# A change to a kernel

A Trainium2 kernel in raw Bass. Each change is traced through the code before it is run; then its result is given, and at the end why.

## The inputs

From the reference program:

~~~python
D_MODEL = 1024
BATCH = 1
SEQ = 256
DEPTH = 2
GRID_W = 64
CTX_LEN = 256
D_MIX = 1024
HEAD_DIM = 64
EPS = 1e-6
A_GROUPS = 4
A_WIDTH = A_GROUPS * HEAD_DIM
CHUNK = 128
B_HEADS = 8
B_KV_HEADS = 2
B_GROUP = B_HEADS // B_KV_HEADS
B_WIDTH = B_HEADS * HEAD_DIM
B_KV_WIDTH = B_KV_HEADS * HEAD_DIM
Q_BLOCK = 128
ATTN_SCALE = HEAD_DIM ** -0.5
ROPE_THETA = 10000.0
HALF_ROT = HEAD_DIM // 2
ROPE_FREQS = HALF_ROT // 2
C_HEADS = 4
C_WIDTH = C_HEADS * HEAD_DIM
M_CHUNK = 128
F_BIAS_LO = 3.0
F_BIAS_HI = 6.0
SPLIT_SIZES = (A_WIDTH, A_WIDTH, A_WIDTH,
               B_WIDTH, B_KV_WIDTH, B_KV_WIDTH, B_WIDTH,
               C_WIDTH, C_WIDTH, C_WIDTH, C_WIDTH, C_WIDTH, 4 * C_HEADS)
D_IN = 3 * A_WIDTH + 2 * B_WIDTH + 2 * B_KV_WIDTH + 5 * C_WIDTH + 4 * C_HEADS
N_MIXERS = 2
N_A_LAYERS = (DEPTH + 1) // 2
N_B_LAYERS = DEPTH // 2
ATTN_SCALE_2 = HEAD_DIM ** -0.5
A_DILATED = ((128, 1), (512, 4), (2048, 16))
A_N_GROUPS = 3
B_HEADS_2 = D_MODEL // HEAD_DIM
def setup_inputs(seed=0):
    out = dict(first_inputs(seed))
    for name, value in second_inputs(seed + 1).items():
        if name != "x":
            out[name + "_2"] = value
    return out
def setup_inputs(seed=0):
    import zlib
    import numpy as np
    out = dict(_drawn_inputs(seed))
    spreads = {}
    factors = {'b_ada': 4.506,
     'g_norm': 5.502,
     'b_s': 8.0,
     'g_q': 8.0,
     'g_k': 8.0,
     'g_head': 8.0,
     'norm_mix_2': 8.0,
     'norm_ffn_2': 4.813,
     'rel_bias_2': 4.696,
     'a_q_norm_2': 8.0,
     'a_k_norm_2': 8.0,
     'b_f_bias_2': 8.0,
     'b_q_norm_2': 8.0,
     'b_k_norm_2': 8.0,
     'router_group_b_2': 7.751,
     'router_expert_b_2': 8.0}
    for name, (base, spread) in spreads.items():
        noise = np.random.default_rng([zlib.crc32(name.encode()), seed]).standard_normal(out[name].shape)
        drawn = base * np.exp(spread * noise) if base else spread * noise
        out[name] = __import__('jax').numpy.asarray(drawn.astype(out[name].dtype))
    for name, factor in factors.items():
        out[name] = (out[name] * factor).astype(out[name].dtype)
    return out
~~~

## The kernel

This version passes the check below. Parts that the changes do not touch are left out, as marked.

~~~python
from contextlib import ExitStack
import numpy as np
import concourse.bass as bass
from concourse import mybir
F32 = mybir.dt.float32
ALU = mybir.AluOpType
ACT = mybir.ActivationFunctionType
AX = mybir.AxisListType
D = 1024
KB = D // 128
T = 4
LAT = (2, 3)
# ... lines 13 to 19 stand in the diff
RING = 6
SLOT = 2048
GELU = 0.7978845608028654
N_EXP = 16
# ... lines 24 to 27 left out
NVA = 80
K_ID, K_J, K_U, K_L, K_MU, K_ML, K_ONE, K_COS, K_SIN, K_W4, K_EPS = 0, 128, 256, 384, 512, 640, 768, 896, 1024, 1152, 1156
NK = 1157
HANKEL = 384
DILATION = ((128, 1), (512, 4), (2048, 16))
def attention_jobs_block1(layer):
    return [(t, h) for t in (range(T) if layer == 0 else LAT) for h in range(8)]
def ring_items():
    items = []
    def chunk(kind, layer, lo, hi):
        for half in range(2):
            items.append((kind, layer, lo, hi, half))
    for c in range(6):
        chunk("ada", 0, c * 512, c * 512 + 512)
# ... lines 42 to 54 left out
    for half in range(2):
# ... lines 56 to 71 left out
def build(nc, A, out, stop=None):
    es = ExitStack()
    with es:
# ... lines 75 to 79 left out
        Pf = sb("P", T * D_IN)
        P = Pf.rearrange("p (t d) -> p t d", t=T)
        Qf = sb("Q", 5120)
# ... lines 83 to 86 left out
        acc = sb("acc", 4 * 512).rearrange("p (a s n) -> p a s n", a=2, s=2)
        GR = sb("GR", 2 * D).rearrange("p (s d) -> p s d", s=2)
        GF = GR[:, 1, :]
        K = sb("K", NK)
        VA, VB, VD = sb("VA", NVA), sb("VB", 48), sb("VD", 96)
        vrows = Qf[:, 4000:4384]
        silu_c = sb("silu_c", 24)
        M1 = sb("M1", 96).rearrange("p (l s j) -> p l s j", l=2, s=2)
        M2 = sb("M2", 96).rearrange("p (l j) -> p l j", l=2)
        A1 = sb("A1", 32).rearrange("p (l s j) -> p l s j", l=2, s=2)
        A2 = sb("A2", 32).rearrange("p (l s j) -> p l s j", l=2, s=2)
        GQK = sb("GQK", 2 * 128).rearrange("p (l d) -> p l d", l=2)
        GH = sb("GH", 512).rearrange("p (l d) -> p l d", l=2)
        BG = sb("BG", 32).rearrange("p (l d) -> p l d", l=2)
        G2 = sb("G2", 4 * 64).rearrange("p (a d) -> p a d", a=4)
# ... lines 102 to 104 left out
        RELB = sb("RELB", 48, rows=33)
        WS = sb("WS", 2 * 4 * 128).rearrange("p (l g q) -> p l g q", l=2, g=4)
        Ef = sb("E", 2 * 768)
        E = Ef.rearrange("p (a n) -> p a n", a=2)
# ... lines 109 to 115 left out
        ps = es.enter_context(nc.psum_tensor("ps", [128, 4096], F32))[:, :]
        hankel = nc.dram_tensor("hankel", [3, 48, HANKEL], F32).ap()
        def bank(b, lo=0, hi=512):
            return ps[:, b * 512 + lo:b * 512 + hi]
        ident = K[:, K_ID:K_ID + 128]
# ... lines 121 to 137 left out
        gtmp = sm(64)
        lnm, lnv = sm(16), sm(16)
        sem = {}
        def S(name):
            if name not in sem:
                sem[name] = es.enter_context(nc.semaphore(name))
            return sem[name]
# ... lines 145 to 147 left out
            items = items[:stop[1]]
        for name in ("const_in", "rows_in", "x_in", "oh_in", "chain_dve", "chain_act", "pe_freed", "dve_freed",
                     "vec_T", "vec_cols", "silu_e", "silu_done", "ada_sums", "ada_cols", "mods_done",
                     "sq_sum", "xs", "xs_T", "xt_act", "xt_dve", "proj", "evict", "a2d", "d2a", "p2d", "d2p",
# ... lines 152 to 158 stand in the diff
                self.n = {}
            def up(self, name, k=1):
                self.n[name] = self.n.get(name, 0) + k
                return self.n[name]
# ... lines 163 to 165 left out
        for it in items:
            flat += [it + (pair, part) for pair in range(N_EXP // 2) for part in range(6)] if it[0] == "moe" else [it]
        index = {}
        for n, it in enumerate(flat):
            index[it] = n
        def slot(n):
            return ring[:, (n % RING) * SLOT:(n % RING + 1) * SLOT]
        def item_ready(eng, n):
            eng.wait_ge(full[n % RING], 16 * fills[n])
        fills, per_slot = [], [0] * RING
        for n, it in enumerate(flat):
            per_slot[n % RING] += 2 if it[0] == "moe" and it[3] < 4 else 1
            fills.append(per_slot[n % RING])
        def dma_item(sp, n):
            it = flat[n]
            s = full[n % RING]
            if it[0] == "bwf":
                src = A["b_w_in_2"][0, :, 3072:3088].rearrange("(k p) n -> p k n", p=128)
                dst = slot(n)[:, 0:KB * 16].rearrange("p (k n) -> p k n", k=KB)
            else:
                kind, layer, lo, hi, half = it
                w = A[{"ada": "w_ada", "ada2": "w_ada_2", "win": "w_in", "wout": "w_out", "awin": "a_w_in_2",
                       "awout": "a_w_out_2", "bwin": "b_w_in_2", "bwout": "b_w_out_2"}[kind]]
                src = w[layer, half * 512:half * 512 + 512, lo:hi].rearrange("(k p) n -> p k n", p=128)
                dst = slot(n)[:, 0:4 * (hi - lo)].rearrange("p (k n) -> p k n", k=4)
            sp.dma_start(dst, src).then_inc(s, 16)
# ... lines 192 to 197 stand in the diff
                continue
            first = len(it) < 5 or it[4] == 0
            if kind == "win":
                if first:
                    units += T if it[1] == 0 or CTX_LAST[CHUNKS.index(it[2:4])] else 2
            elif kind in ("awin", "bwin", "bwf"):
                if first:
                    units += 2
            elif kind in ("wout", "awout", "bwout"):
                if first:
                    if it[2] == 0:
                        units += 18 if kind == "wout" else 8
                    outs += T if kind == "wout" and it[1] == 0 else 2
                released.append(("outp", outs))
                continue
            else:
                _, layer, pair, part = it
                released.append(("moe_gu", 32 * layer + 4 * pair + (2, 2, 4, 4)[part]) if part < 4 else
                                ("moe_y", 16 * layer + 2 * pair + part - 3))
                continue
            released.append(("proj", units))
        def used(n):
            name, value = released[n]
# ... lines 221 to 223 left out
        def _(sp):
            n = 0
            while n < len(flat):
# ... lines 227 to 233 left out
                def pair_items(pair, free):
                    for part in range(6):
                        m = first + part
                        free(part)
                        if part < 4:
                            d4 = slot(m).rearrange("p (k w n) -> p k w n", k=4, w=2)
                            lo = (part % 2) * 512
                            for w, name in enumerate(("w_gate_2", "w_up_2")):
                                src = A[name][layer, bass.ds(pair * 2 + part // 2, 1), lo:lo + 512, :]
                                sp.dma_start(d4[:, :, w, :], src.rearrange("e (k p) n -> p (e k) n", p=128)
                                             ).then_inc(full[m % RING], 16)
                        else:
                            src = A["w_down_2"][layer, bass.ds(pair * 2 + part - 4, 1)]
                            sp.dma_start(slot(m).rearrange("p (k n) -> p k n", k=2),
                                         src.rearrange("e (k p) n -> p (e k) n", p=128)).then_inc(full[m % RING], 16)
# ... lines 249 to 256 left out
            for t in LAT:
                sp.dma_start(out[0, (t - 2) * 128:(t - 1) * 128, :], X[:, t, :]).then_inc(S("out_done"), 16)
            sp.wait_ge(S("out_done"), 32)
# ... lines 260 to 287 left out
        def pool_block2(pool):
            pool.wait_ge(S("x_done"), 2)
            for pair in range(8):
                if pair >= 3:
                    pool.wait_ge(S("scores"), JOBS_BLOCK1 + 4 * (pair - 2))
                for g in range(3):
                    base = hankel[g, 16 * g + 2 * pair:16 * g + 2 * pair + 2, :]
                    src = bass.AP(tensor=base.tensor, offset=base.offset, ap=[[1, 128], [HANKEL, 2], [1, 256]])
                    pool.dma_start(HB[:, pair % 3, :, g, :], src).then_inc(S(f"hk_in_{pair % 3}"), 16)
        def act_block2(act, c, link, norm, evict, from_dve, rstd_small, attention, gate_rows_out, s_):
            def qkv(chunks):
                waiting = []
                s = 0
                def transposed():
                    dst, t, slot_ = waiting.pop()
                    act.wait_ge(S("p2a"), c.up("p2a"))
                    s_.activation(dst[:, :, 128 * t:128 * t + 128],
                                  bank(4 + slot_).rearrange("p (a n) -> p a n", a=4), ACT.Copy).then_inc(S("a2p"), 1)
                for kind, _, dst in chunks:
                    for t in range(2):
# ... lines 308 to 318 left out
                        if kind != "v":
                            waiting.append((dst, t, s))
# ... lines 321 to 325 left out
            def moe(i, done):
# ... lines 327 to 329 left out
                for n in (8, 2):
                    from_dve()
                    s_.activation(R[:, 48:48 + n], R[:, 48:48 + n], ACT.Exp).then_inc(S("a2d"), 1)
                with act.Fori(0, N_EXP // 2) as it:
                    for u in range(4):
                        act.wait_ge(S("moe_gu"), it * 4 + (32 * i + u + 1))
                        s_.activation(Ef[:, 256 * u:256 * u + 256], bank(u, 0, 256), ACT.Tanh, scale=0.5
                                      ).then_inc(S("moe_exp"), 1)
                    for u in range(4):
                        act.wait_ge(S("moe_T"), it * 4 + (32 * i + u + 1))
# ... lines 340 to 358 left out
            s_.activation(BB[:, 0:32], BB[:, 0:32], ACT.Ln, bias=ones[:, 0:1]).then_inc(S("a2d"), 1)
# ... lines 360 to 365 left out
        def dve_block2(dve, c, link, to, tt, ts, from_act, from_pe, ada, ada_cols, mods, norm, attention, out_proj, v):
# ... lines 367 to 391 left out
            def moe(i):
# ... lines 393 to 432 left out
                with dve.Fori(0, N_EXP // 2) as it:
                    k = 0
                    def chained(ins):
                        nonlocal k
                        k += 1
                        ins.then_inc(S("moe_dve"), 1)
                        dve.wait_ge(S("moe_dve"), it * steps + (8 * steps * i + k))
                    for e in range(2):
                        chained(v.tensor_copy(GC[:, 2 * e:2 * e + 2], GT[:, bass.ds(it * 4 + 2 * e, 2)]))
                        for t in range(2):
                            u = 2 * e + t
                            dve.wait_ge(S("moe_exp"), it * 4 + (32 * i + u + 1))
# ... lines 445 to 460 left out
            for half in range(2):
                def adas(n):
                    if n % 3 == 2:
                        ch = 2 * (3 * half + n // 3)
# ... lines 465 to 488 left out
            to("d2p", v.tensor_copy(NCUM, bank(6, 0, 256)[0:16, :]))
# ... lines 490 to 496 left out
        def pe_block2(pe, c, mm, tp, ada, norm, unit, project, from_dve, attention, gate_rows, out_proj, gate_sets):
            gate_sets[0] = 1
            def qkv(kind_, l, chunks, after=None):
                waiting = []
                s = 0
                def transposes():
                    slot_ = waiting.pop()
                    from_dve()
                    if c.up("qk") > 2:
                        pe.wait_ge(S("a2p"), c.at("a2p") - 1)
# ... lines 507 to 509 left out
                    ins.then_inc(S("p2a"), 1)
                    c.up("a2p")
                for n, (kind, lo, _) in enumerate(chunks):
                    its = [index[(kind_, l, lo, lo + 512, h)] for h in range(2)]
                    for t in LAT:
# ... lines 515 to 517 left out
                        if kind != "v":
                            waiting.append(s)
# ... lines 520 to 523 left out
                pe.wait_ge(S("a2p"), c.at("a2p"))
# ... lines 525 to 529 left out
            def moe(i):
# ... lines 531 to 542 left out
                with pe.Fori(0, N_EXP // 2) as it:
# ... lines 544 to 556 left out
                    for e in range(2):
                        for t in range(2):
                            u = 2 * e + t
                            pe.wait_ge(S("moe_hid"), it * 4 + (32 * i + u + 1))
# ... lines 561 to 565 left out
                        for t in range(2):
                            u = 2 * e + t
                            pe.wait_ge(S("moe_hT"), it * 4 + (32 * i + u + 1))
# ... lines 569 to 576 left out
            pe.wait_ge(S("mods_done"), 3)
# ... lines 578 to 612 left out
            mm(bank(6, 128, 256)[0:16, :], LF[:, 16:32], tri[0], start=False, stop=True).then_inc(S("p2d"), 1)
# ... lines 614 to 631 left out
        XS = Pf[:, 0:T * D].rearrange("p (t d) -> p t d", t=T)
        KD = PTf[:, 0:1024].rearrange("p (t a n) -> p t a n", t=T, a=2)
# ... lines 634 to 638 left out
        def _(pool):
            nc.gpsimd.memset(RELB[32:33, :], NEG).then_inc(S("chain_pool"), 1)
            pool.dma_start(RELB[0:32, :], A["rel_bias_2"]).then_inc(S("rel_in"), 16)
            pool.wait_ge(S("hk_sb"), 1)
            pool.dma_start(hankel.rearrange("g c j -> c g j"),
                           Qf[0:48, 0:3 * HANKEL].rearrange("c (g j) -> c g j", g=3)).then_inc(S("hk_out"), 16)
# ... lines 645 to 648 left out
        def _(act):
            c = Count()
            s_ = nc.scalar
            def link(ins):
                ins.then_inc(S("chain_act"), 1)
# ... lines 654 to 664 stand in the diff
                src = A[name]
                if name == "b_s":
                    src = src.rearrange("l g p -> (l g) p")
                elif len(src.shape) == 1:
                    src = src.rearrange("(k p) -> k p", p=128)
                else:
                    src = src.rearrange("l (k p) -> (l k) p", p=128)
# ... lines 672 to 677 stand in the diff
            act.dma_start(Pf[0:33, 5000:5000 + 3 * HANKEL], A["bucket_onehot"]).then_inc(S("oh_in"), 16)
            for l in range(2):
                load(GQK[:, l, 0:64], b128(A["g_q"][l]))
                load(GQK[:, l, 64:128], b128(A["g_k"][l]))
                load(GH[:, l, :], b128(A["g_head"][l]))
                load(BG[:, l, :], b128(A["b_gates"][l]))
                load(RB[:, l, 0:4], b128(A["router_group_b_2"][l]))
                load(RB[:, l, 4:20], b128(A["router_expert_b_2"][l]))
                load(RW[:, l, :, 0:4], A["router_group_w_2"][l].rearrange("(k p) n -> p k n", p=128))
                load(RW[:, l, :, 4:20], A["router_expert_w_2"][l].rearrange("(k p) n -> p k n", p=128))
                load(WS[:, l], A["w_s"][l].rearrange("g p q -> p g q"))
# ... lines 689 to 697 stand in the diff
                    link(ins)
# ... lines 699 to 709 stand in the diff
                        lo, hi = (256, 512) if s == 0 else (0, 256)
                        ins = s_.activation(XT[:, k, lo:hi], bank(k, lo, hi), ACT.Identity,
                                            scale=scale(s)[:, k:k + 1], bias=shift(s)[:, k:k + 1])
                    ins.then_inc(S("xt_act"), 1)
            def evict(dst, src):
                u = c.up("evict") - 1
                act.wait_ge(S("proj"), u + 1)
                s_.activation(dst, src(bank(u % 4)), ACT.Copy).then_inc(S("evict"), 1)
            def from_dve():
                act.wait_ge(S("d2a"), c.up("d2a"))
            def tanh(dst, src, scale=0.5):
                s_.activation(dst, src, ACT.Tanh, scale=scale).then_inc(S("a2d"), 1)
            def rstd_small(dst, src, n):
                from_dve()
                link(s_.activation(dst, src, ACT.Ln, scale=1.0 / n, bias=eps))
                s_.activation(dst, dst, ACT.Exp, scale=-0.5).then_inc(S("a2d"), 1)
            def silu_part(lo, hi, tiles, w):
                from_dve()
                n = len(tiles)
                tanh(w[:, 0:n * (hi - lo)].rearrange("p (t n) -> p t n", t=n),
                     P[:, tiles[0]:tiles[0] + n, lo:hi])
            def gelu_part(tiles):
# ... lines 732 to 734 left out
            def post(l, ci, L):
                if ci == 0:
                    from_dve()
                    link(s_.activation(BB[:, 0:32], BB[:, 0:32], ACT.Exp, scale=-1.0))
                    s_.activation(BB[:, 0:32], BB[:, 0:32], ACT.Ln, bias=ones[:, 0:1]).then_inc(S("a2d"), 1)
                    silu_part(CZ, CZ + 256, L, Ef)
                elif ci == 2:
                    rstd_small(hr, hs, HD)
                    silu_part(AZ, AZ + 256, L, Ef)
                elif ci == 3:
                    for t in range(0, len(L), 2):
                        gelu_part(L[t:t + 2])
                    rstd_small(lnv, lnv, HD)
                elif ci == 5:
                    silu_part(CO, CO + 256, L, Ef)
                elif ci == 6:
                    for t in range(0, len(L), 2):
                        silu_part(BZ, BZ + 512, L[t:t + 2], Ef)
            def attention(jobs):
                J = len(jobs)
                for step in range(J + 1):
                    if step < J:
# ... lines 757 to 761 left out
                        s_.activation(E[:, j % 2, 0:w], ps[:, 1024 * (j % 2):1024 * (j % 2) + w], ACT.Exp,
# ... lines 763 to 765 left out
                    if j >= 0:
                        c.up("jobs")
                        nb = jobs[j]
                        if nb > 1:
# ... lines 770 to 773 left out
                            s_.activation(PT[:, j % 2, a * 128:nb * 128], bank(5, 0, (nb - a) * 128), ACT.Copy
                                          ).then_inc(S("pt_act"), 1)
            def block1(l):
                L = list(range(T)) if l == 0 else list(LAT)
                if l == 0:
                    act.wait_ge(S("x_in"), 16 * T)
                    act.wait_ge(S("const_in"), 16)
                    act.wait_ge(S("hk_ps"), 3)
# ... lines 782 to 795 stand in the diff
                    pass
                for a in range(4):
                    evict(QT[:, a, L[0] * 128:512], lambda b: b[:, L[0] * 128:512])
                for a in range(2):
                    evict(KT[:, a, :], lambda b: b)
# ... lines 801 to 806 stand in the diff
                    if q % 4 >= 2 or l == 0:
                        from_dve()
                        s_.activation(ZM[:, q, :], ZM[:, q, :], ACT.Exp).then_inc(S("a2d"), 1)
                attention([2 if t < 2 else 4 for t, _ in attention_jobs_block1(l)])
                for j in range(4):
                    for d in range(2):
                        if j >= 2 or l == 0:
                            act.wait_ge(S("p2a"), c.up("p2a"))
                            s_.activation(E[:, d, 0:512], bank(4 + d), ACT.Copy).then_inc(S("a2p"), 1)
# ... lines 816 to 819 left out
            def gate_rows_out(n):
                for s in range(n):
                    act.wait_ge(S("gate_rows"), c.up("gate_rows"))
                    s_.activation(GR[:, s, :], ps[:, 2048 + 1024 * s:3072 + 1024 * s], ACT.Copy
# ... lines 824 to 832 left out
            for t in LAT:
                s_.activation(X[:, t, :], X[:, t, :], ACT.Identity, scale=rstd[:, t:t + 1]).then_inc(S("xs"), 1)
            if stop is not None and stop[0] < 3:
                return
            act_block2(act, c, link, norm, evict, from_dve, rstd_small, attention, gate_rows_out, s_)
        @block.vector
        def _(dve):
            c = Count()
            v = nc.vector
            def link(ins):
                ins.then_inc(S("chain_dve"), 1)
                dve.wait_ge(S("chain_dve"), c.up("chain_dve"))
            def to(name, ins):
                ins.then_inc(S(name), 1)
                dve.wait_ge(S(name), c.up(name))
            def tt(out_, a, b, op):
                return v.tensor_tensor(out_, a, b, op)
            def ts(out_, a, s1, s2=None, op0=ALU.mult, op1=ALU.add):
                return v.tensor_scalar(out_, a, s1, s2, op0, op1) if s2 is not None else \
                    v.tensor_scalar(out_, a, s1, None, op0)
# ... lines 853 to 855 left out
                dve.wait_ge(S("p2d"), c.up("p2d"))
            link(v.memset(hs, 1.0))
            dve.wait_ge(S("const_in"), 16)
            dve.wait_ge(S("vec_T"), 1)
# ... lines 860 to 880 stand in the diff
                    item_ready(dve, n)
                    w = slot(n).rearrange("p (k n) -> p k n", k=4)
# ... lines 883 to 889 stand in the diff
                                ins = v.scalar_tensor_tensor(o, w[:, kk, :], sc, o, ALU.mult, ALU.add)
                            if (kk, s) != (3, len(sides) - 1):
                                link(ins)
                    to("dve_freed", ins)
                ada_cols()
                pending.append((kind, l, ch, a))
            def ada_cols():
                if pending:
                    kind, l, ch, a = pending.pop()
                    dve.wait_ge(S("ada_cols"), a + 1)
                    src = bank(6 + a % 2, 0, 8).rearrange("p (s j) -> p s j", s=2)
                    if kind == "ada":
                        link(tt(M1[:, l, :, 4 * ch:4 * ch + 4], src,
                                rows(VB[:, l * 24 + 4 * ch:l * 24 + 4 * ch + 4], 2), ALU.add))
                    else:
                        link(tt(M2[:, l, 4 * ch:4 * ch + 4], src[:, 0, :],
                                VD[:, l * 48 + 4 * ch:l * 48 + 4 * ch + 4], ALU.add))
            def mods(kind, l):
                ada_cols()
                if kind == "ada":
                    for s in range(2):
                        ins = v.scalar_tensor_tensor(A1[:, l, s, :], M1[:, l, s, 8:16], 1.0,
                                                     VA[:, VG + 8 * l:VG + 8 * l + 8], ALU.add, ALU.mult)
                        if s == 0:
                            link(ins)
                else:
                    for s, (at, col) in enumerate(((VNM, 8), (VNF, 32))):
                        ins = v.scalar_tensor_tensor(A2[:, l, s, :], M2[:, l, col:col + 8], 1.0,
                                                     VA[:, at + 8 * l:at + 8 * l + 8], ALU.add, ALU.mult)
                        if s == 0:
                            link(ins)
                to("mods_done", ins)
            def norm(tiles, scale, shift):
                for k in range(1, KB, 2):
                    dve.wait_ge(S("xs_T"), c.up("xs_T", 2))
                    for s in ((0, 1) if len(tiles) == 4 else (0,)):
                        lo, hi = (256, 512) if s == 0 else (0, 256)
                        ins = v.tensor_scalar(XT[:, k, lo:hi], bank(k, lo, hi), scale(s)[:, k:k + 1],
                                              shift(s)[:, k:k + 1], ALU.mult, ALU.add)
                    ins.then_inc(S("xt_dve"), 1)
# ... lines 930 to 1010 left out
            def post(l, ci, L):
                if ci == 0:
                    gates(l)
                    silu_part(CZ, CZ + 256, L, Ef)
                elif ci == 2:
                    qk_norm(l)
                    silu_part(AZ, AZ + 256, L, Ef)
                elif ci == 3:
                    for t in range(0, len(L), 2):
                        gelu_part(L[t:t + 2])
                    layer_norm_v(L)
                elif ci == 5:
                    link(ts(P[:, :, CK:CV], P[:, :, CK:CV], 0.125))
                    for t in range(T):
                        link(v.tensor_copy(VX[:, t, :, 0:64], P[:, t, CV:CO].rearrange("p (h d) -> p h d", h=4)))
                        link(v.memset(VX[:, t, :, 64:65], 1.0))
                    silu_part(CO, CO + 256, L, Ef, sigmoid=True)
                elif ci == 6:
                    for t in range(0, len(L), 2):
                        silu_part(BZ, BZ + 512, L[t:t + 2], Ef)
            def attention(jobs, outs):
                J = len(jobs)
                for step in range(J + 2):
# ... lines 1034 to 1045 left out
                    if j >= 0:
                        link(v.reciprocal(rinv[:, j % 4:j % 4 + 1], rsum[:, j % 4:j % 4 + 1]))
                        dve.wait_ge(S("pv"), c.up("pv"))
                        to("attn_out", v.tensor_scalar(outs[j], bank(6 + j % 2, 0, 64), rinv[:, j % 4:j % 4 + 1],
                                                       None, ALU.mult))
            def out_proj(tiles, side):
                dve.wait_ge(S("gate_rows_sb"), c.up("gate_rows_sb", len(set(side(t) for t in tiles))))
                for n in range(2):
                    for t in tiles:
# ... lines 1055 to 1057 left out
                        to("outp_used", tt(Ef[:, 0:512], bank(u % 4), GR[:, side(t), n * 512:n * 512 + 512], ALU.mult))
                        ins = tt(x, x, Ef[:, 0:512], ALU.add)
                        if (n, t) != (1, tiles[-1]):
                            link(ins)
                to("x_done", ins)
            def block1(l):
                L = list(range(T)) if l == 0 else list(LAT)
                norm(range(T), lambda s: A1[:, l, s, :], lambda s: M1[:, l, s, 0:8])
                for k, (lo, hi) in enumerate(CHUNKS):
                    if l == 0 and k < 6:
                        ada("ada", 1, k)
                    elif l == 1 and k < 6:
# ... lines 1070 to 1079 stand in the diff
                from_pe()
                to("d2p", v.tensor_copy(Ef[:, 0:512], bank(4)))
                n = len(L)
                from_pe()
                for g in range(4):
                    src = ps[:, 5 * 512 + g * 256:5 * 512 + g * 256 + 64 * n].rearrange("p (t d) -> p t d", t=n)
                    u = P[:, L[0]:L[0] + n, AU + 64 * g:AU + 64 * g + 64]
                    link(v.scalar_tensor_tensor(u, src, VA[:, VBS + 4 * l + g:VBS + 4 * l + g + 1], u,
# ... lines 1088 to 1093 stand in the diff
                    emit = q % 4 >= 2 or l == 0
                    if emit:
                        z4 = ZM[:, q, :].rearrange("p (h s) -> p h s", h=4)
                        link(tt(z4, src, rows(mask[q // 4], 4), ALU.add))
                    to("d2p", v.reduce_max(ZA[:, 4 * q:4 * q + 4], src, AX.X))
# ... lines 1099 to 1115 left out
                to("d2a", ts(expm, expm, -1.0))
# ... lines 1117 to 1150 left out
            def mlstm(l):
                link(v.memset(ST, 0.0))
                for j in range(4):
# ... lines 1154 to 1157 left out
                            to("d2p", tt(VW[:, d], VX[:, tile_of(j, d)], bc(wk[:, 4 * q:4 * q + 4], 65), ALU.mult))
# ... lines 1159 to 1184 left out
                    if j < 3:
                        for d in range(2):
                            q = 4 * d + j
                            for h in range(4):
                                pr, r = h // 2, slice(64 * (h % 2), 64 * (h % 2) + 64)
                                st = ST4[r, d, pr, :]
                                ins = v.scalar_tensor_tensor(st, st, decay[r, 4 * q + h:4 * q + h + 1],
                                                             bank(6 + d, 260 + 65 * pr, 325 + 65 * pr)[r, :], ALU.mult, ALU.add)
# ... lines 1193 to 1201 stand in the diff
            if stop is not None and stop[0] < 2:
                return
            block1(1)
            dve.wait_ge(S("xs"), 10)
            dve.wait_ge(S("gf_in"), 16)
            ins = tt(X[:, 2:4, :], X[:, 2:4, :], rows(GF, 2), ALU.mult)
            to("x_done", ins)
            if stop is not None and stop[0] < 3:
                return
            dve_block2(dve, c, link, to, tt, ts, from_act, from_pe, ada, ada_cols, mods, norm, attention, out_proj, v)
        @block.tensor
        def _(pe):
            c = Count()
            mm = nc.tensor.matmul
            def tp(o, i):
# ... lines 1217 to 1250 stand in the diff
                    pe.wait_ge(S("evict"), u - 3)
                fill(bank(u % 4)).then_inc(S("proj"), 1)
            def project(b, t, its, lo, hi, width, kk=4):
                for half, n in enumerate(its):
                    item_ready(pe, n)
                    w = slot(n)[:, 0:kk * width].rearrange("p (k n) -> p k n", k=kk)
                    for k in range(kk):
                        ins = mm(b[:, 0:hi - lo], XT[:, half * kk + k, 128 * t:128 * t + 128], w[:, k, lo:hi],
                                 start=(half == 0 and k == 0), stop=(half == len(its) - 1 and k == kk - 1))
                return ins
            def from_dve(n=1):
                pe.wait_ge(S("d2p"), c.up("d2p", n))
            def attention(jobs, scores, values):
# ... lines 1264 to 1271 left out
                for step in range(J + 2):
# ... lines 1273 to 1287 left out
                    if j >= 0:
# ... lines 1289 to 1291 left out
                        for b in range(jobs[j]):
                            ins = mm(bank(6 + j % 2, 0, 64), PT[:, j % 2, 128 * b:128 * b + 128], values(j, b),
# ... lines 1294 to 1296 left out
            def gate_rows(cols):
                for s, col in enumerate(cols):
                    for k in range(KB):
                        ins = mm(ps[:, 2048 + 1024 * s + 128 * k:2048 + 1024 * s + 128 * k + 128],
                                 col[:, k:k + 1].to_broadcast([128, 128]), ident, start=True, stop=True)
                    ins.then_inc(S("gate_rows"), 1)
            def out_proj(kind, l, tiles):
                pe.wait_ge(S("evict"), c.at("proj"))
                for n in range(2):
                    its = [index[(kind, l, n * 512, n * 512 + 512, h)] for h in range(2)]
                    for t in tiles:
# ... lines 1308 to 1310 left out
                        project(bank(u % 4), t, its, 0, 512, 512).then_inc(S("outp"), 1)
                outp0[0] = c.at("outp")
            outp0, gate_sets = [0], [0]
            def block1(l):
# ... lines 1315 to 1321 stand in the diff
                        r = (lo, hi) if (l == 0 or t >= 2) else CTX_LAST[k]
                        if r:
                            unit(lambda b: project(b, t, its, r[0] - lo, r[1] - lo, hi - lo))
                    if k < 6:
                        if l == 0:
                            ada(2)
                        else:
                            ada(1)
                            ada(1)
                from_dve()
                pe.wait_ge(S("mods_done"), l + 2)
                for d in range(2):
                    mm(bank(7, 16 * d, 16 * d + 16), tri[d], LF[:, 16 * d:16 * d + 16], start=True, stop=True)
                mm(bank(7, 32, 64), ones, LF, start=True, stop=True).then_inc(S("p2d"), 1)
                for a in range(4):
                    unit(lambda b: [tp(b[:, 128 * t:128 * t + 128], P[:, t, BQ + 128 * a:BQ + 128 * a + 128]) for t in L][-1])
                for a in range(2):
                    unit(lambda b: [tp(b[:, 128 * t:128 * t + 128],
                                       KD[:, t, a, :]) for t in range(T)][-1])
                for col in (CQ, CK):
                    for a in range(2):
                        unit(lambda b: [tp(b[:, 128 * t:128 * t + 128], P[:, t, col + 128 * a:col + 128 * a + 128]) for t in L][-1])
# ... lines 1344 to 1369 left out
                for j in range(4):
# ... lines 1371 to 1383 left out
                    if j < 3:
                        from_dve(2)
                        for d in range(2):
                            t = tile_of(j, d)
                            for h in range(4):
                                ins = mm(bank(6 + d, 260 + 65 * (h // 2), 325 + 65 * (h // 2))[hr_[h], :],
                                         P[:, t, CK + 64 * h:CK + 64 * h + 64], VW[:, d, h, :], start=True, stop=True)
                            ins.then_inc(S("p2d"), 1)
                    if emit:
                        for d in range(2):
# ... lines 1394 to 1397 left out
                            ins.then_inc(S("p2a"), 1)
                            for h in range(4):
                                mm(bank(2 * d + h % 2, 65 * (h // 2), 65 * (h // 2) + 65), MQT[hr_[h], h // 2, 128 * t:128 * t + 128],
                                   ST4[hr_[h], d, h // 2, :], start=True, stop=True)
                        for d in range(2):
                            t = tile_of(j, d)
                            pe.wait_ge(S("a2p"), c.up("a2p"))
                            for h in range(4):
                                ins = mm(bank(6 + d, 65 * h, 65 * h + 65), E[:, d, 128 * h:128 * h + 128],
                                         VX[:, t, h, :], start=True, stop=True)
                            ins.then_inc(S("p2d"), 1)
                from_dve()
                for kb in range(8):
                    unit(lambda b: [tp(b[:, 128 * t:128 * t + 128], P[:, t, YB[kb]:YB[kb] + 128]) for t in L][-1])
# ... lines 1412 to 1419 stand in the diff
            if stop is not None and stop[0] < 2:
                return
            block1(1)
            if stop is not None and stop[0] < 3:
                return
            pe_block2(pe, c, mm, tp, ada, norm, unit, project, from_dve, attention, gate_rows, out_proj, gate_sets)
def constants():
# ... lines 1427 to 1436 left out
    for t in range(2):
        s = 128 * t + i
        for half, at in ((0, s // 64), (1, s % 64)):
            angle = at.astype(np.float32)[:, None] * freqs
            lo = K_COS + 64 * t + 32 * half
# ... lines 1442 to 1459 left out
def program(arrays, stop=None):
    from concourse import bacc
    nc = bacc.Bacc("TRN2", target_bir_lowering=False, num_devices=1)
    A = {n: nc.dram_tensor("in_" + n, a.shape, F32, kind="ExternalInput").ap() for n, a in arrays.items()}
# ... lines 1464 to 1473 left out
~~~

## The check

Each version is built for the chip and then run in the instruction-level simulator with its race detector on. The run must end, and the outputs must be finite and agree with the reference within bounds. A version can fail by a data race, a semaphore race, a deadlock, NaN or inf, wrong values, a read of memory that it has not written, or a refusal by the build. The simulator fills memory that was never written with NaN and refuses most reads of bytes that still belong to an earlier tile.

## Change 1, to the kernel above

~~~diff
--- before.py
+++ after.py
@@ -13,7 +13,7 @@
 HD = 64
 EPS = 1e-6
 NEG = -1e30
-NROWS = 32
+NROWS = 23
 X_DONE = 7
 D_IN = 3344
 AU, AV, AZ, BQ, BK, BV, BZ, CQ, CK, CV, CO, CZ, CG = 0, 256, 512, 768, 1280, 1408, 1536, 2048, 2304, 2560, 2816, 3072, 3328
@@ -152,7 +152,7 @@
                      "p2a", "a2p", "x_done", "scores", "nmax_s", "probs", "probs_T", "pt_dve", "pt_act", "pv",
                      "attn_out", "gate_rows", "gate_rows_sb", "yT", "yT_act", "yT_dve", "outp", "hk_ps", "hk_sb", "hk_out", "hk_in",
                      "hk_used", "moe_gu", "moe_exp", "moe_hid", "moe_T", "moe_hT", "moe_y", "moe_free_pe", "moe_gcol",
-                     "out_done", "chain_pool", "gf_in", "rel_in", "hk_in_0", "hk_in_1", "hk_in_2", "moe_dve"):
+                     "out_done", "chain_pool", "gf_in", "rel_in", "hk_in_0", "hk_in_1", "hk_in_2", "moe_dve", "vec_in", "ada_pe_freed"):
             S(name)
         class Count:
             def __init__(self):
@@ -192,6 +192,9 @@
         released, units, outs, dve_items = [], 0, 0, 0
         for n, it in enumerate(flat):
             kind = it[0]
+            if kind == "ada" and it[1] == 0 and it[2] // 512 % 2 == 1:
+                released.append(("ada_pe_freed", it[2] // 1024 + 1) if it[4] == 0 else ("p2a", it[2] // 1024 + 1))
+                continue
             if kind in ("ada", "ada2"):
                 dve_items += 1
                 released.append(("dve_freed", dve_items))
@@ -654,11 +657,10 @@
                 act.wait_ge(S("chain_act"), c.up("chain_act"))
             def b128(ap):
                 return ap.partition_broadcast(128)
-            act.dma_start(K, A["consts"]).then_inc(S("const_in"), 16)
             n = 0
             def load(dst, src):
                 nonlocal n
-                act.dma_start(dst, src).then_inc(S("rows_in"), 16)
+                act.dma_start(dst, src).then_inc(S("rows_in" if n >= 9 else "vec_in"), 16)
                 n += 1
             for name, at in (("c", VC), ("c_ctx", VCC), ("c_2", VC2), ("g_norm", VG), ("norm_mix_2", VNM),
                              ("norm_ffn_2", VNF), ("b_s", VBS)):
@@ -672,6 +674,7 @@
                 load(vrows[at:at + src.shape[0], 0:128], src)
             load(vrows[0:48, 128:256], A["b_ada"].rearrange("l (k p) -> (l k) p", p=128))
             load(vrows[0:96, 256:384], A["b_ada_2"].rearrange("l (k p) -> (l k) p", p=128))
+            act.dma_start(K, A["consts"]).then_inc(S("const_in"), 16)
             for t in range(T):
                 act.dma_start(X[:, t, :], A["ctx" if t < 2 else "x"][0, (t % 2) * 128:(t % 2) * 128 + 128, :]
                               ).then_inc(S("x_in"), 16)
@@ -689,9 +692,14 @@
             for a, name in enumerate(("a_q_norm_2", "a_k_norm_2", "b_q_norm_2", "b_k_norm_2")):
                 load(G2[:, a, :], b128(A[name][0]))
             load(FB, b128(A["b_f_bias_2"][0]))
-            assert n == NROWS, n
+            assert n == NROWS + 9, n
             act.wait_ge(S("vec_cols"), 1)
             s_.activation(silu_c, VA[:, 0:24], ACT.Tanh, scale=0.5).then_inc(S("silu_e"), 1)
+            def ada_rows():
+                for i in range(3):
+                    act.wait_ge(S("p2a"), c.up("p2a"))
+                    s_.activation(Ef[0:2, 512 * i:512 * i + 512], bank(4 + i % 2)[0:2, :], ACT.Copy
+                                  ).then_inc(S("a2p"), 1)
             def rstd_of(tiles, scratch):
                 for t in tiles:
                     ins = s_.activation(scratch[t], X[:, t, :], ACT.Square, accum_out=ss[:, t:t + 1])
@@ -699,11 +707,15 @@
                 a, b = tiles[0], tiles[-1] + 1
                 link(s_.activation(rstd[:, a:b], ss[:, a:b], ACT.Ln, scale=1.0 / D, bias=eps))
                 link(s_.activation(rstd[:, a:b], rstd[:, a:b], ACT.Exp, scale=-0.5))
-            def norm(tiles, scale, shift):
+            def norm(tiles, scale, shift, mods=0):
                 rstd_of(tiles, {t: XS[:, t, :] for t in tiles})
                 for t in tiles:
                     s_.activation(XS[:, t, :], X[:, t, :], ACT.Identity, scale=rstd[:, t:t + 1]
                                   ).then_inc(S("xs"), 1)
+                if mods == 1:
+                    ada_rows()
+                if mods:
+                    act.wait_ge(S("mods_done"), mods)
                 for k in range(0, KB, 2):
                     act.wait_ge(S("xs_T"), c.up("xs_T", 2) - 1)
                     for s in ((0, 1) if len(tiles) == 4 else (0,)):
@@ -782,14 +794,14 @@
                 else:
                     act.wait_ge(S("x_done"), l)
                     act.dma_start(GF, b128(A["g_final"])).then_inc(S("gf_in"), 16)
-                act.wait_ge(S("mods_done"), l + 1)
-                norm(range(T), lambda s: A1[:, l, s, :], lambda s: M1[:, l, s, 0:8])
+                norm(range(T), lambda s: A1[:, l, s, :], lambda s: M1[:, l, s, 0:8], mods=l + 1)
                 for k, (lo, hi) in enumerate(CHUNKS):
                     for t in range(T):
                         rng = (lo, hi) if (t >= 2 or l == 0) else CTX_LAST[k]
                         if rng:
                             evict(P[:, t, rng[0]:rng[1]], lambda b, r=rng: b[:, 0:r[1] - r[0]])
-                    post(l, k, L)
+                    if k < 6:
+                        post(l, k, L)
                 if l == 0:
                     act.wait_ge(S("hk_out"), 16)
                 else:
@@ -801,6 +813,7 @@
                 for m in (MQT, MKT):
                     for a in range(2):
                         evict(m[:, a, L[0] * 128:512], lambda b: b[:, L[0] * 128:512])
+                post(l, 6, L)
                 from_dve()
                 s_.activation(args, args, ACT.Exp).then_inc(S("a2d"), 1)
                 for q in range(8):
@@ -860,21 +873,12 @@
             link(v.tensor_copy(VA, bank(6, 0, NVA)))
             link(v.tensor_copy(VB, bank(6, 80, 128)))
             to("vec_cols", v.tensor_copy(VD, bank(6, 128, 224)))
-            dve.wait_ge(S("rows_in"), 16 * NROWS)
-            link(ts(GQK[:, :, 0:64], GQK[:, :, 0:64], 0.125))
-            link(ts(G2[:, 0:4:2, :], G2[:, 0:4:2, :], 0.125))
             dve.wait_ge(S("silu_e"), 1)
             link(ts(silu_c, silu_c, 0.5, 0.5))
-            link(tt(silu_c, silu_c, VA[:, 0:24], ALU.mult))
-            for g in range(3):
-                dve.wait_ge(S("hk_ps"), g + 1)
-                ins = v.tensor_copy(Qf[0:48, g * HANKEL:(g + 1) * HANKEL], bank(g, 0, HANKEL)[0:48, :])
-                if g < 2:
-                    link(ins)
-            to("hk_sb", ins)
+            to("silu_done", tt(silu_c, silu_c, VA[:, 0:24], ALU.mult))
             pending = []
             def ada(kind, l, ch):
-                a = c.up("ada") - 1
+                a, b_ = c.up("ada") - 1, c.up("ada_dve") % 2
                 sides = ((0, 0), (1, 8)) if kind == "ada" else ((0, 16),)
                 for half in range(2):
                     n = index[(kind, l, ch * 512, ch * 512 + 512, half)]
@@ -883,7 +887,7 @@
                     for kk in range(4):
                         k = half * 4 + kk
                         for s, col in sides:
-                            o, sc = acc[:, a % 2, s, :], silu_c[:, col + k:col + k + 1]
+                            o, sc = acc[:, b_, s, :], silu_c[:, col + k:col + k + 1]
                             if k == 0:
                                 ins = v.tensor_scalar(o, w[:, kk, :], sc, None, ALU.mult)
                             else:
@@ -1070,10 +1074,12 @@
                         ada("ada2", 0, 2 * k)
                         ada("ada2", 0, 2 * k + 1)
                     units = 4 if (l == 0 or CTX_LAST[k]) else 2
+                    if k == 6:
+                        mods("ada" if l == 0 else "ada2", 1 - l)
+                        to("d2p", v.memset(gtmp[:, 0:1], 0.0))
                     dve.wait_ge(S("evict"), c.up("evict", units))
-                    post(l, k, L)
-                mods("ada" if l == 0 else "ada2", 1 - l)
-                to("d2p", v.memset(gtmp[:, 0:1], 0.0))
+                    if k < 6:
+                        post(l, k, L)
                 from_pe()
                 link(v.tensor_copy(BB, bank(7, 0, 64)))
                 to("d2p", tt(Z, LI, BB[:, 0:32], ALU.subtract))
@@ -1088,6 +1094,7 @@
                                                 ALU.add, ALU.mult))
                 y = P[:, L[0]:L[0] + n, AU:AV]
                 link(tt(y, y, P[:, L[0]:L[0] + n, AZ:BQ], ALU.mult))
+                post(l, 6, L)
                 for q in range(8):
                     from_pe()
                     src = bank((4, 7)[q % 2]).rearrange("p (h s) -> p h s", h=4)
@@ -1193,9 +1200,20 @@
                                 if (d, h) != (1, 3):
                                     link(ins)
                         to("d2p", ins)
-            for ch in range(6):
+            for ch in range(0, 6, 2):
                 ada("ada", 0, ch)
+                ada_cols()
+                pending.append(("ada", 0, ch + 1, c.up("ada") - 1))
             mods("ada", 0)
+            for g in range(3):
+                dve.wait_ge(S("hk_ps"), g + 1)
+                ins = v.tensor_copy(Qf[0:48, g * HANKEL:(g + 1) * HANKEL], bank(g, 0, HANKEL)[0:48, :])
+                if g < 2:
+                    link(ins)
+            to("hk_sb", ins)
+            dve.wait_ge(S("rows_in"), 16 * NROWS)
+            link(ts(GQK[:, :, 0:64], GQK[:, :, 0:64], 0.125))
+            link(ts(G2[:, 0:4:2, :], G2[:, 0:4:2, :], 0.125))
             if stop is not None and stop[0] < 1:
                 return
             block1(0)
@@ -1217,34 +1235,47 @@
                 n = i.shape[0]
                 return nc.tensor.transpose(o, i, ident[0:n, 0:n])
             pe.wait_ge(S("const_in"), 16)
-            pe.wait_ge(S("rows_in"), 16 * NROWS)
+            pe.wait_ge(S("vec_in"), 16 * 9)
             tp(bank(6, 0, 80), vrows[0:80, 0:128])
             tp(bank(6, 80, 128), vrows[0:48, 128:256])
             tp(bank(6, 128, 224), vrows[0:96, 256:384]).then_inc(S("vec_T"), 1)
-            pe.wait_ge(S("oh_in"), 16)
-            pe.wait_ge(S("rel_in"), 16)
-            pe.wait_ge(S("chain_pool"), 1)
-            for g in range(3):
-                mm(bank(g, 0, HANKEL)[0:48, :], RELB[0:33, :], Pf[0:33, 5000 + g * HANKEL:5000 + (g + 1) * HANKEL],
-                   start=True, stop=True).then_inc(S("hk_ps"), 1)
             pe.wait_ge(S("vec_cols"), 1)
             def ada(sides):
-                a = c.up("ada") - 1
-                pe.wait_ge(S("dve_freed"), 2 * (a + 1))
+                a, n = c.up("ada") - 1, c.up("ada_dve")
+                pe.wait_ge(S("dve_freed"), 2 * n)
                 for s in range(sides):
                     for j in range(4):
-                        ins = mm(bank(6 + a % 2, 4 * s + j, 4 * s + j + 1), acc[:, a % 2, s, 128 * j:128 * j + 128],
+                        ins = mm(bank(6 + a % 2, 4 * s + j, 4 * s + j + 1), acc[:, n % 2, s, 128 * j:128 * j + 128],
                                  ones[:, 0:1], start=True, stop=True)
                 ins.then_inc(S("ada_cols"), 1)
-            def norm(tiles):
-                for k in range(KB):
+            def ada_rows(ch):
+                for half in range(2):
+                    n = index[("ada", 0, 512 * ch, 512 * ch + 512, half)]
+                    item_ready(pe, n)
+                    w = slot(n).rearrange("p (k n) -> p k n", k=4)
+                    for k in range(4):
+                        ins = mm(bank(4 + (ch // 2) % 2)[0:2, :], silu_c[:, 4 * half + k:4 * half + k + 9:8], w[:, k, :],
+                                 start=(half == 0 and k == 0), stop=(half == 1 and k == 3))
+                    if half == 0:
+                        ins.then_inc(S("ada_pe_freed"), 1)
+                ins.then_inc(S("p2a"), 1)
+            def ada_row_cols(ch):
+                a, i = c.up("ada") - 1, ch // 2
+                pe.wait_ge(S("a2p"), c.up("a2p"))
+                for j in range(4):
+                    ins = mm(bank(6 + a % 2, j, j + 5)[:, 0:5:4], Ef[0:2, 512 * i + 128 * j:512 * i + 128 * j + 128],
+                             ident[0:2, 0:2], start=True, stop=True)
+                ins.then_inc(S("ada_cols"), 1)
+            def norm(tiles, blocks=range(KB)):
+                for k in blocks:
                     for t in tiles:
                         if k == 0:
                             pe.wait_ge(S("xs"), c.up("xs"))
                         ins = tp(bank(k, 128 * t, 128 * t + 128), XS[:, t, 128 * k:128 * k + 128])
                     ins.then_inc(S("xs_T"), 1)
-                pe.wait_ge(S("xt_act"), c.up("xt_act", 4))
-                pe.wait_ge(S("xt_dve"), c.up("xt_dve", 4))
+                if k == KB - 1:
+                    pe.wait_ge(S("xt_act"), c.up("xt_act", 4))
+                    pe.wait_ge(S("xt_dve"), c.up("xt_dve", 4))
             def unit(fill):
                 u = c.up("proj") - 1
                 if u >= 4:
@@ -1315,7 +1346,7 @@
                 L = list(range(T)) if l == 0 else list(LAT)
                 n = len(L)
                 pe.wait_ge(S("mods_done"), l + 1)
-                norm(range(T))
+                norm(range(T), range(4 if l == 0 else 0, KB))
                 for k, (lo, hi) in enumerate(CHUNKS):
                     its = [index[("win", l, lo, hi, h)] for h in range(2)]
                     for t in range(T):
@@ -1412,8 +1443,20 @@
                 gate_sets[0] = 2 if l == 0 else 1
                 gate_rows([M1[:, l, s, 16:24] for s in range(gate_sets[0])])
                 out_proj("wout", l, L)
-            for ch in range(6):
+            pe.wait_ge(S("silu_done"), 1)
+            for ch in (1, 3, 5):
+                ada_rows(ch)
                 ada(2)
+                if ch == 1:
+                    pe.wait_ge(S("oh_in"), 16)
+                    pe.wait_ge(S("rel_in"), 16)
+                    pe.wait_ge(S("chain_pool"), 1)
+                    for g in range(3):
+                        mm(bank(g, 0, HANKEL)[0:48, :], RELB[0:33, :], Pf[0:33, 5000 + g * HANKEL:5000 + (g + 1) * HANKEL],
+                           start=True, stop=True).then_inc(S("hk_ps"), 1)
+                ada_row_cols(ch)
+            pe.wait_ge(S("hk_sb"), 1)
+            norm(range(T), range(4))
             if stop is not None and stop[0] < 1:
                 return
             block1(0)
~~~

### Trace

1. Hunks in order.
- NROWS goes from 32 to 23. `vec_in` and `ada_pe_freed` are added.
- Release entries of odd layer-0 `ada` items become `ada_pe_freed` or `p2a`.
- ACT: the first 9 loads signal `vec_in`, the consts DMA moves after them, and new `ada_rows` copies banks 4/5 into Ef. `norm` takes `mods`, and post 6 moves after the MQT/MKT evicts.
- DVE: the hankel copies and the `rows_in` wait move behind `mods("ada", 0)`. `silu_done` is signalled, `acc` is indexed by `ada_dve`, `mods` and the d2p memset move ahead of the chunk 6 evict wait, and post 6 moves later. The start loop handles only even chunks.
- PE: new `ada_rows` writes banks 4/5 and new `ada_row_cols` writes bank 6 + a % 2. The hankel matmuls move, and blocks 0..3 of the first norm run before block1.

2. Load counts. Seven named loads plus two b_ada loads make 9 on `vec_in`. Then 2 × 9 = 18, plus 4, plus 1 makes 23 on `rows_in`. The assertion compares 32 with 23 + 9, and it holds. PE waits for 144 = 16 × 9 before it transposes `vrows`.

3. Does PE lose its order on WS and the router weights, since it no longer waits for `rows_in`? DVE waits for 16 × 23 before block1(0). PE passes `from_dve()` after the chunk loop, on a d2p that DVE signals later than that wait. The printed reads are covered through that edge; WS's reader itself is in left-out lines.

4. Ring release. Items 0..11 are six chunks by two halves. Chunk 1 is items 2 and 3, released at `ada_pe_freed` 1 and `p2a` 1. Chunk 3 is items 6 and 7 at 2, and chunk 5 is items 10 and 11 at 3. PE increments `ada_pe_freed` on the last matmul of half 0 and `p2a` after half 1. Even chunks give six `dve_freed`, matching `dve_items`. Layer-1 items continue from 7 on both sides.

5. Row matmuls. The stationary slice `silu_c[:, 4*half+k : ...+9 : 8]` has columns q and q + 8, which are the two sides. The output is [2, 512], one full bank. Banks are 4, 5, 4 for ch 1, 3, 5, and ACT reads 4, 5, 4. The third write to bank 4 comes after PE waited for a2p ≥ 1, so ACT's first copy is done. Ef receives 3 × 512 = 1536 columns, its whole size. In `ada_row_cols` K = 2, M = 128, N = 2, and outputs land in columns j and j + 4, as `4*s + j` wants. Values are right.

6. Deadlock at the start? ACT waits for hk_ps ≥ 3 before norm. PE issues those matmuls after `ada(2)` with dve_freed ≥ 2, and only then waits for a2p ≥ 1. ACT can then square, scale and copy. DVE's first `ada_cols()` needs ada_cols ≥ 1, already signalled. Later, hk_sb follows `mods`, which needs ada_cols 6, and PE posts that before waiting for hk_sb. No cycle appears.

7. `acc` buffers: DVE has `ada_dve` 1, 2, 3 and picks 1, 0, 1. PE picks n % 2 = 1, 0, 1. DVE's third fill of buffer 1 follows its wait for ada_cols ≥ 1, so PE has finished reading it.

8. Banks 6 and 7 carry the column results. Is each one read before PE writes it again? DVE by hand:
- ch 0: a = 0, dve_freed reaches 2. The explicit `ada_cols()` waits for 1 and reads bank 6. Then a = 1 is pending.
- ch 2: a = 2, the accumulation runs, `to("dve_freed", ins)` reaches 4. Only then does the `ada_cols()` at the end of `ada` pop a = 1, wait for ada_cols ≥ 2 and read bank 7, columns 0..7. Then a = 2 is pending, and the explicit call waits for 3 and reads bank 6. Then a = 3 is pending.
- ch 4: dve_freed reaches 6, and only then is a = 3 popped from bank 7.

9. PE by hand:
- ch 1: `ada(2)` waits dve_freed ≥ 2 and writes a = 0 in bank 6. `ada_row_cols(1)` writes a = 1 in bank 7, ada_cols = 2.
- ch 3: `ada_rows(3)` writes bank 5. `ada(2)` waits for dve_freed ≥ 4 and writes a = 2 in bank 6; DVE read a = 0 before that count, so this closes. `ada_row_cols(3)` waits for a2p ≥ 2 and writes a = 3 in bank 7, columns 0..7.

10. What orders DVE's read of a = 1 before PE's write of a = 3? The latest DVE event PE has seen is dve_freed 4, which comes before the read. a2p 2 is ACT's copy of bank 5, which depends on PE's p2a 2 and earlier ACT work. The ring items of chunk 3 depend on dve_freed 1 and 2. No edge follows the read.

11. The old loop does not share this: PE for a waited for dve_freed ≥ 2(a + 1), and DVE had popped a − 2 inside the call for a − 1, before those increments. Here the odd a has no DVE accumulation, so its PE write has no later `dve_freed` to gate it. The same gap recurs for a = 5 in bank 7: PE has dve_freed ≥ 6, while DVE reads a = 3 after that count.

12. The bytes are the same eight columns on 128 partitions. The Trainium skill's page "PSUM — Partial Sum Buffer" says accesses by two engines to one bank × quadrant must be semaphore-guarded and are not arbitrated. In usual timing DVE's tiny read starts just after dve_freed 4 while PE does eight small matmuls first, so values may well come out right; the order is still missing.

13. Remaining places. Norm blocks 0..3 write banks 0..3 after hk_sb ≥ 1, when DVE has copied banks 0..2. Blocks 4..7 follow mods_done ≥ 1, after every read of banks 6 and 7, and a2p 3 covers banks 4 and 5. XS ends at column 4095, below the one-hot rows at 5000. Post 6 sits after DVE's `from_pe` for the products, so Ef is free, and ACT and DVE place it at the same point in their d2a order.

14. Weighing: counts, values and progress hold on the printed lines. The fault met first is the unordered pair on bank 7, the DVE read of a = 1 against the PE write of a = 3, missing on every schedule, though physical overlap needs unlucky timing. The forecast is a data race reported by the detector.

Verdict before the run: it fails with a data race (chance of passing: 9 in 100).

### Result

The version failed with a data race.

~~~text
PsumBankConflict: PSUM bank conflict (core 0): PE WRITE(ps) and the earlier DVE READ(ps) both use PSUM bank 7, partitions 0-31, and nothing orders them: the earlier instruction is DVE instruction #40 and engine PE is only synchronized with DVE instructions through #39.
Prior Instruction I-2176 : DVE TensorTensor wait:S[ada_cols]>=2 out=[dt.float32@M1_set+4:[[96, 128], [24, 2], [1, 4]]] in=[dt.float32@ps_set+3584:[[4096, 128], [1, 8]], dt.float32@VB_set+4:[[48, 128], [0, 2], [1, 4]]] op=AluOpType.add  update:S[chain_dve]++1
Current Instruction I-5834 :  PE Matmult wait:S[a2p]>=2 out=[dt.float32@ps_set+3584:[[4096, 128], [4, 2]]] in=[dt.float32@K_set:[[1157, 2], [1, 2]], dt.float32@E_set+512:[[1536, 2], [1, 128]]] start_tensor_calc=True stop_tensor_calc=True tile_size=(32, 128) tile_position=(0, 0) 
~~~

## Trying a fix

Step 10 found it: I-5834 (`a2p` ≥ 2) is PE's a = 3 write to bank 7. DVE #40, I-2176 (`ada_cols` ≥ 2), is the a = 1 read; PE knows DVE only through #39. Popping the odd chunk before the next `ada` orders a = 3 and a = 5 alike.

~~~diff
--- before.py
+++ after.py
@@ -1202,4 +1202,5 @@
                         to("d2p", ins)
             for ch in range(0, 6, 2):
+                ada_cols()
                 ada("ada", 0, ch)
                 ada_cols()
~~~

DVE now reads a = 1 before `dve_freed` 3 and 4, and a = 3 before 5 and 6, so PE's `ada(2)` waits cover both reads. The new early waits need `ada_cols` 2 and 4, which PE posts from rows already loadable and ACT's copies; no cycle appears. DVE and PE overlap less. The main risk is a hidden second fault in the moved post 6 or the norm blocks. Chance of passing: 77 in 100.

The patched version passed the check.

The run confirms that the patched version ends in the simulator with no race and values within bounds; it was not run on a chip. The patch cures the fault for a = 3 and a = 5, yet adds more order than needed: DVE starts no multiply of chunks 2 and 4 until ACT's copy and PE's column products of the preceding odd chunk are done. The wait for `ada_cols` 2 also takes in what the try left out: PE posts it after its waits for `oh_in`, `rel_in` and `chain_pool` and after the hankel matmuls, and ACT's first copy follows the squares and scalings of its first norm. That overlap is given up; the rest of the change stays.

## Why change 1 failed

Two engines' accesses to one PSUM bank × quadrant need a semaphore between them. The rule comes from the message and from the PSUM page, which says that hardware does not arbitrate. Before the change, PE's `2 * (a + 1)` wait counted DVE increments issued after the read of a − 2. A chip could raise `PSUM_COLLISION` or add the wrong columns into `M1`; whether it would in usual timing is not run.

The trace in hindsight. Steps 8 to 10 decided it, and they hold. The recurrence in step 11 also holds in the code: a = 3 is popped after `dve_freed` 6, while PE's write of a = 5 has behind it only `dve_freed` 6, from `ada(2)`, and `a2p` 3, and neither follows the read. The failing run stopped before it, so it is not run; in the patched version DVE reads a = 3 before `dve_freed` 5, which closes it. Step 3 on the reader of WS and step 13 on Ef lean partly on left-out lines. The failing run does not settle them, nor step 6's progress beyond the stop. The patched version keeps the orders of steps 3 and 13 and adds DVE waits to those of step 6; it passed in the simulator.

To carry over. When work moves off an engine whose increment also told the writer that an older result had been read, recheck every reuse of the double-buffered PSUM bank: find an increment on the read itself, or on a later compute instruction or drain of the reading engine, that the next writer waits for, directly or through another engine's waits.
